# A change to a kernel

A Trainium2 kernel in Tile. Each change is traced through the code before it is run; then its result is given, and at the end why.

## The inputs

From the reference program:

~~~python
D_MODEL = 1024
BATCH = 1
SEQ = 1024
DEPTH = 2
DEC_BATCH = 1
DEC_SEQ = 64
PAST_LEN = 256
CHUNK = 64
N_MIXERS = 2
N_POOL = (DEPTH + 1) // 2
N_HGRN = DEPTH // 2
POOL_WINDOWS = (2, 4, 8, 16)
POOL_GROUPS = len(POOL_WINDOWS)
POOL_GW = D_MODEL // POOL_GROUPS
POOL_CACHE = min(max(POOL_WINDOWS) - 1, PAST_LEN)
HG_HEAD_DIM = 128
HG_HEADS = D_MODEL // HG_HEAD_DIM
D_FF = 2816
CONV_W = 3
EPS = 1e-6
kernel_name = 'pool_hgrn2_convffn_stream_step'
F32 = jnp.float32
_drawn_inputs = setup_inputs
def setup_inputs(seed: int = 0) -> dict:
    key = jax.random.key(seed)
    ks = jax.random.split(key, 18)
    n = jax.random.normal
    D, F = D_MODEL, D_FF
    return {
        'x_prompt': n(ks[0], (BATCH, SEQ, D), F32),
        'x_sample': n(ks[1], (DEC_BATCH, DEC_SEQ, D), F32),
        'state_pool': n(ks[2], (N_POOL, DEC_BATCH, POOL_CACHE, D), F32),
        'state_hgrn': 0.5 * n(ks[3], (N_HGRN, DEC_BATCH, HG_HEADS, HG_HEAD_DIM, HG_HEAD_DIM), F32),
        'state_ffn_conv': n(ks[4], (DEPTH, DEC_BATCH, CONV_W - 1, F), F32),
        'norm_mix_g': 1.0 + 0.02 * n(ks[5], (DEPTH, D), F32),
        'pool_w': n(ks[6], (N_POOL, POOL_GROUPS, POOL_GW, POOL_GW), F32) * POOL_GW ** -0.5,
        'pool_scale': 1.0 + 0.1 * n(ks[7], (N_POOL, D), F32),
        'hgrn_w_in': n(ks[8], (N_HGRN, D, 4 * D), F32) * D ** -0.5,
        'hgrn_lb_logits': 0.1 * n(ks[9], (DEPTH, D), F32),
        'hgrn_norm_g': 1.0 + 0.02 * n(ks[10], (N_HGRN, D), F32),
        'hgrn_w_out': n(ks[11], (N_HGRN, D, D), F32) * D ** -0.5,
        'norm_ffn_g': 1.0 + 0.02 * n(ks[12], (DEPTH, D), F32),
        'ffn_w_up': n(ks[13], (DEPTH, D, 2 * F), F32) * D ** -0.5,
        'ffn_conv_w': n(ks[14], (DEPTH, CONV_W, F), F32) * CONV_W ** -0.5,
        'ffn_conv_b': 0.01 * n(ks[15], (DEPTH, F), F32),
        'ffn_w_down': n(ks[16], (DEPTH, F, D), F32) * F ** -0.5,
        'norm_out_g': 1.0 + 0.02 * n(ks[17], (D,), F32),
    }
def setup_inputs(seed=0):
    import zlib
    import numpy as np
    out = dict(_drawn_inputs(seed))
    spreads = {}
    factors = {'hgrn_norm_g': 7.268, 'ffn_conv_b': 8.0, 'norm_out_g': 2.871}
    for name, (base, spread) in spreads.items():
        noise = np.random.default_rng([zlib.crc32(name.encode()), seed]).standard_normal(out[name].shape)
        drawn = base * np.exp(spread * noise) if base else spread * noise
        out[name] = __import__('jax').numpy.asarray(drawn.astype(out[name].dtype))
    for name, factor in factors.items():
        out[name] = (out[name] * factor).astype(out[name].dtype)
    return out
~~~

## The kernel

This version passes the check below. Parts that the changes do not touch are left out, as marked.

~~~python
from contextlib import ExitStack
import numpy as np
import concourse.bass as bass
import concourse.tile as tile
from concourse import mybir
# ... lines 6 to 11 stand in the diff
ALU = mybir.AluOpType
AX = mybir.AxisListType
P = 128
D = 1024
ND = 8
# ... lines 17 to 28 stand in the diff
PG_CB = PG_CW + 2 * 3 * NF
PG_HIST = PG_CB + 2 * NF
PG_N = PG_HIST + 2 * 2 * NF
@with_exitstack
def trunk_kernel(ctx: ExitStack, tc: tile.TileContext, xtok, xs_tok, hist_tok, xf, par, gmix, pw, winm, ident_in,
                 masks_in, w_up, w_dn, w_in, w_out, s0, y_out, npool, nhg, nconv):
    nc = tc.nc
    PSUM = bass.MemoryType.PSUM
    cons = ctx.enter_context(tc.tile_pool(name="cons", bufs=1))
    xp = ctx.enter_context(tc.tile_pool(name="xp", bufs=1))
    hnp = ctx.enter_context(tc.tile_pool(name="hnp", bufs=1))
# ... lines 40 to 45 stand in the diff
    def bankA(nm):
        return pA.tile([P, 512], F32, name=nm, tag="A")
    def bankB(nm):
        return pB.tile([P, 512], F32, name=nm, tag="B")
    queue = []
    loaded = {}
    def q_add(key, src):
        queue.append((key, src))
    nload = [0]
    def pump(upto_key=None, n=0):
        todo = n
        if upto_key is not None and upto_key not in loaded:
            while True:
                key, src = queue.pop(0)
                load(key, src)
                if key == upto_key:
                    break
        while todo > 0 and queue:
            key, src = queue.pop(0)
            load(key, src)
            todo -= 1
    def load(key, src):
        i = nload[0]
        nload[0] += 1
        raw = rawp.tile([P, D], F32, name=f"raw{i}", tag="raw")
        nc.sync.dma_start(raw, src)
        hi = wp.tile([P, D], F32R, name=f"whi{i}", tag="whi")
        lo = wp.tile([P, D], F32R, name=f"wlo{i}", tag="wlo")
        nc.scalar.copy(hi, raw)
        nc.gpsimd.tensor_tensor(lo, raw, hi.bitcast(F32), op=ALU.subtract)
        loaded[key] = (hi, lo)
    def get(key):
        if key not in loaded:
            pump(key)
        return loaded[key]
    def mm3(ps, w, wsl, a_hi, a_lo, first, last):
        nc.tensor.matmul(ps, w[0][:, wsl], a_hi, start=first, stop=False)
        nc.tensor.matmul(ps, w[0][:, wsl], a_lo, start=False, stop=False)
        nc.tensor.matmul(ps, w[1][:, wsl], a_hi, start=False, stop=last)
    def split(hi, lo, src, lo_eng):
        nc.scalar.copy(hi, src)
        lo_eng.tensor_tensor(lo, src, hi.bitcast(F32), op=ALU.subtract)
    def ffn_units(l, js):
        for j in js:
            q_add(("up", l, j), w_up[l, j])
            q_add(("up", l, NF + j), w_up[l, NF + j])
        for j in js:
            q_add(("dn", l, j), w_dn[l, j])
    groups = [[2 * i, 2 * i + 1] for i in range(10)] + [[20], [21]]
    q_add(("pw", 0), pw[0])
    q_add(("pw", 1), pw[1])
    for g in groups:
        ffn_units(0, g)
# ... lines 99 to 107 stand in the diff
    nc.scalar.dma_start(ident, ident_in)
    prm = cons.tile([P, PG_N], F32, name="prm")
    nc.scalar.dma_start(prm, par)
    masks = cons.tile([P, 6, NMAX], U8, name="masks")
    mraw = rawp.tile([P, D], F32, name="mraw", tag="raw")
    nc.scalar.dma_start(mraw[:, :6 * P], masks_in)
    for i in range(3):
        nc.gpsimd.tensor_copy(masks[:, :, i * P:(i + 1) * P], mraw[:, :6 * P].rearrange("p (l t) -> p l t", l=6))
    ncv = [cons.tile([P, NF, 4], F32, name=f"ncv{l}") for l in range(2)]
# ... lines 117 to 122 stand in the diff
        t = tiny.tile([P, 5, 16], F32, name=f"nt_{nm}", tag="newton")
        m, hm, y, a = (t[:, i, :nb] for i in range(4))
        inv = 1.0 / ss[1]
        nc.vector.tensor_scalar(m, ss[0], inv, EPS, op0=ALU.mult, op1=ALU.add)
        nc.vector.tensor_scalar(a.bitcast(I32), m.bitcast(I32), 1, None, op0=ALU.logical_shift_right)
        nc.vector.tensor_scalar(y.bitcast(I32), a.bitcast(I32), -1, 0x5F3759DF, op0=ALU.mult, op1=ALU.add)
        nc.vector.tensor_scalar(hm, m, -0.5, None, op0=ALU.mult)
        for _ in range(3):
            nc.vector.tensor_tensor(a, y, y, op=ALU.mult)
            nc.vector.tensor_tensor(a, a, hm, op=ALU.mult)
            nc.vector.scalar_tensor_tensor(y, a, 1.5, y, op0=ALU.add, op1=ALU.mult)
        return y
    def blocks(c):
        n = NCOL[c]
        return [(b * P, min(P, n - b * P)) for b in range((n + P - 1) // P)]
    def norm(c, gbase, nm, final=False):
        n = NCOL[c]
        acc = tmp.tile([P, NMAX], F32, name=f"acc_{nm}", tag="acc")
        for d in range(ND):
            if d == 0:
                nc.scalar.activation(acc[:, :n], x[c][:, 0, :], AF.Square)
            else:
                sq = tmp.tile([P, NMAX], F32, name=f"sq_{nm}{d}", tag="sq")
                nc.scalar.activation(sq[:, :n], x[c][:, d, :], AF.Square)
                nc.gpsimd.tensor_tensor(acc[:, :n], acc[:, :n], sq[:, :n], op=ALU.add)
        pt = bankB(f"nps_{nm}")
        blk = blocks(c)
        for i, (o, w) in enumerate(blk):
            nc.tensor.transpose(pt[:w, i * P:(i + 1) * P], acc[:, o:o + w], ident)
        ss = tiny.tile([P, 16], F32, name=f"ss_{nm}", tag="ss")
        full = sum(1 for _, w in blk if w == P)
        if full < len(blk):
            nc.gpsimd.memset(ss[:, :len(blk)], 1.0)
        nc.vector.tensor_reduce(ss[:, :full], pt[:, :full * P].rearrange("p (b f) -> p b f", f=P), axis=AX.X, op=ALU.add)
        for i, (o, w) in enumerate(blk):
            if w < P:
                nc.vector.tensor_reduce(ss[:w, i:i + 1], pt[:w, i * P:(i + 1) * P], axis=AX.X, op=ALU.add)
        r = rstd((ss[:, :len(blk)], D), len(blk), nm)
        pr = bankB(f"nr_{nm}")
        for i, (o, w) in enumerate(blk):
            nc.tensor.transpose(pr[:, o:o + w], r[:w, i:i + 1].to_broadcast([w, P]), ident[:w, :w])
        for d in range(ND):
            t = tmp.tile([P, NMAX], F32, name=f"hn_{nm}{d}", tag="t", bufs=3)
            nc.vector.scalar_tensor_tensor(t[:, :n], x[c][:, d, :], col(gbase, d), pr[:, :n], op0=ALU.mult, op1=ALU.mult)
            if final:
# ... lines 168 to 229 stand in the diff
                pe = bankA(f"pe{c}{e}")
                for kt in range(2):
                    wsl = slice((g % 2) * 512 + kt * 256 + (e % 2) * P, (g % 2) * 512 + kt * 256 + (e % 2) * P + P)
                    mm3(pe[:, :n], w2, wsl, hn_hi[c][:, 2 * g + kt, :], hn_lo[c][:, 2 * g + kt, :], kt == 0, kt == 1)
# ... lines 234 to 242 stand in the diff
                npmt, nsmp = CH[c][1:]
                wg, wv = get(("up", l, j)), get(("up", l, NF + j))
                pg = bankA(f"pg{l}_{j}_{c}")
                pv = bankA(f"pv{l}_{j}_{c}")
# ... lines 247 to 253 stand in the diff
                    prev = gext[(j, c - 1)]
                    nc.gpsimd.tensor_copy(ge[:, 0:2], prev[:, NMAX:NMAX + 2])
                gext[(j, c)] = ge
                nc.scalar.copy(ge[:, 2:2 + npmt], pg[:, :npmt])
                wd = n
                if nsmp:
                    hb = PG_HIST + (l * NF + j) * 2
                    nc.gpsimd.tensor_copy(ge[:, npmt + 2:npmt + 4], prm[:, hb:hb + 2])
                    nc.scalar.copy(ge[:, npmt + 4:npmt + 4 + nsmp], pg[:, npmt:n])
                    wd = n + 2
                    nc.gpsimd.tensor_copy(ncv[l][:, j, 0:2], ge[:, npmt:npmt + 2])
# ... lines 265 to 289 stand in the diff
                        for jj, j in enumerate(js):
                            up(j, jj, c, hid[c])
                        if last:
                            down(js, c, hid[c])
                            after(c)
                else:
                    for jj, j in enumerate(js):
                        for c in range(3):
                            up(j, jj, c, hid[c])
                if not last:
                    for c in range(3):
                        down(js, c, hid[c])
            nc.scalar.dma_start(nconv[l], ncv[l])
    ffn(0, lambda c: norm(c, PG_MIX1, f"m1{c}"))
    lbt = cons.tile([P, 6, ND], F32, name="lbt")
    lg = prm[:, PG_L0:PG_L0 + 16].rearrange("p (a b) -> p a b", a=2)
    nc.vector.tensor_tensor(lbt[:, 0], lg[:, 0], lg[:, 1], op=ALU.max)
    nc.vector.tensor_tensor(lbt[:, 1], lg[:, 0], lbt[:, 0], op=ALU.subtract)
    nc.vector.tensor_tensor(lbt[:, 2], lg[:, 1], lbt[:, 0], op=ALU.subtract)
    nc.scalar.activation(lbt[:, 1:3], lbt[:, 1:3], AF.Exp)
    nc.vector.tensor_tensor(lbt[:, 3], lbt[:, 1], lbt[:, 2], op=ALU.add)
    nc.vector.reciprocal(lbt[:, 3], lbt[:, 3])
    nc.vector.tensor_tensor(lbt[:, 1], lbt[:, 1], lbt[:, 3], op=ALU.mult)
    nc.vector.tensor_tensor(lbt[:, 2], lbt[:, 2], lbt[:, 3], op=ALU.mult)
# ... lines 314 to 483 stand in the diff
    for g, win in enumerate(WINS):
        for t in range(TW):
            for s in range(t - win + 1, t + 1):
                wm[s + 15, 0, g, t] += np.float32(1.0 / win)
                if s >= 0:
                    wm[s, 1, g, t] += np.float32(1.0 / min(win, t + 1))
                if t < NS:
                    wm[s if s >= 0 else NS + 15 + s, 2, g, t] += np.float32(1.0 / win)
            wm[t + 15, 0, g, t] -= np.float32(1.0)
            wm[t, 1, g, t] -= np.float32(1.0)
            if t < NS:
                wm[t, 2, g, t] -= np.float32(1.0)
    return wm
def _masks():
# ... lines 498 to 500 left out
    for lev in range(6):
        h = 1 << lev
        out[:, lev] = (s // (2 * h) == t // (2 * h)) & (s % (2 * h) < h) & (t % (2 * h) >= h)
    return out.reshape(P, 6 * P)
def kernel(x_prompt, x_sample, state_pool, state_hgrn, state_ffn_conv, norm_mix_g, pool_w, pool_scale, hgrn_w_in,
# ... lines 506 to 509 left out
    A = np.ascontiguousarray
# ... lines 511 to 520 left out
    par = np.concatenate(
        [cols(np.asarray(a)) for a in (norm_mix_g[0], norm_mix_g[1], norm_ffn_g[0], norm_ffn_g[1], norm_out_g,
                                       pool_scale[0], hgrn_norm_g[0], hgrn_lb_logits[0], hgrn_lb_logits[1])]
        + [cols(cw[l, i]) for l in range(2) for i in range(3)]
        + [cols(cb[l]) for l in range(2)]
        + [hist[l].reshape(2, NF, P).transpose(2, 1, 0).reshape(P, 2 * NF) for l in range(2)], axis=1)
    wup = np.asarray(ffn_w_up).reshape(2, ND, P, 2 * NF, P).transpose(0, 3, 2, 1, 4).reshape(2, 2 * NF, P, D)
    wdn = np.asarray(ffn_w_down).reshape(2, NF, P, D)
    win = np.asarray(hgrn_w_in)[0].reshape(ND, P, 4, H, P).transpose(2, 3, 1, 0, 4).reshape(4, H, P, D)
    wout = np.asarray(hgrn_w_out)[0].reshape(H, P, D)
    pwl = np.asarray(pool_w)[0].reshape(2, 2, 2, P, 256).transpose(0, 3, 1, 2, 4).reshape(2, P, D)
    ins = {
        "xtok": xp, "xs_tok": xs, "hist_tok": np.asarray(state_pool)[0, 0],
        "xf0": xft[:, :, 0:384], "xf1": xft[:, :, 384:768], "xf2": xft[:, :, 768:1088],
        "par": par, "gmix": np.asarray(norm_mix_g)[0:1], "pw": pwl, "winm": _window_matrices(),
        "ident": np.eye(P, dtype=np.float32), "masks": _masks(),
# ... lines 537 to 543 stand in the diff
    y = [out(f"y{c}_out", (P, ND, NCOL[c])) for c in range(3)]
    npool = out("npool_out", (2, 15, D))
    nhg = out("nhg_out", (2, H, P, P))
    ncv = out("ncv_out", (2, P, NF, 4))
    i = lambda k: ap[k + "_in"]
    with _tile.TileContext(nc) as tc:
        trunk_kernel(tc, i("xtok"), i("xs_tok"), i("hist_tok"), [i("xf0"), i("xf1"), i("xf2")], i("par"), i("gmix"),
                     i("pw"), i("winm"), i("ident"), i("masks"), i("w_up"), i("w_dn"), i("w_in"), i("w_out"), i("s0"),
                     y, npool, nhg, ncv)
    res = _run(nc, [ins], core_ids=[0]).results[0]
    yt = np.concatenate([res[f"y{c}_out"] for c in range(3)], axis=2).transpose(2, 1, 0).reshape(SEQ + NS, D)
    npl = res["npool_out"]
    nh = res["nhg_out"]
    nv = res["ncv_out"].reshape(2, P, NF, 2, 2).transpose(3, 0, 4, 2, 1).reshape(2, 2, 1, 2, NF * P)
    return (A(yt[:SEQ])[None], A(yt[SEQ:])[None], A(npl[0])[None, None], A(npl[1])[None, None],
            A(nh[0])[None, None], A(nh[1])[None, None], A(nv[0]), A(nv[1]))
~~~

## The check

Each version is built for the chip and then run in the instruction-level simulator with its race detector on. The run must end, and the outputs must be finite and agree with the reference within bounds. A version can fail by a data race, a semaphore race, a deadlock, NaN or inf, wrong values, a read of memory that it has not written, or a refusal by the build. The simulator fills memory that was never written with NaN and refuses most reads of bytes that still belong to an earlier tile. Tile gives a tile its slot at its first write; tiles of one tag take their slots in the order in which the code first writes them, while other ready work may be reordered; a deadlock over slots is found when the kernel is built.

## Change 1, to the kernel above

~~~diff
--- before.py
+++ after.py
@@ -6,6 +6,7 @@
 from concourse._compat import with_exitstack
 F32 = mybir.dt.float32
 F32R = mybir.dt.float32r
+BF16 = mybir.dt.bfloat16
 I32 = mybir.dt.int32
 U8 = mybir.dt.uint8
 AF = mybir.ActivationFunctionType
@@ -17,12 +18,14 @@
 NF = 22
 H = 8
 EPS = 1e-6
+LATS = (1.3, 0.8, 1.6, 5.0, 1.5, 2.5)
 SEQ = 1024
 NS = 64
 CH = [(0, 384, 0), (384, 384, 0), (768, 256, 64)]
 NCOL = [a + b for _, a, b in CH]
 NMAX = 384
 TW = 96
+SLOT = NMAX + 4
 WINS = (2, 4, 8, 16)
 PG_MIX0, PG_MIX1, PG_FFN0, PG_FFN1, PG_OUT, PG_PSC, PG_GN, PG_L0, PG_L1 = (8 * i for i in range(9))
 PG_CW = 72
@@ -40,6 +43,7 @@
     rawp = ctx.enter_context(tc.tile_pool(name="rawp", bufs=2))
     wp = ctx.enter_context(tc.tile_pool(name="wp", bufs=5))
     tmp = ctx.enter_context(tc.tile_pool(name="tmp", bufs=2))
+    wk = ctx.enter_context(tc.tile_pool(name="wk", bufs=1))
     tiny = ctx.enter_context(tc.tile_pool(name="tiny", bufs=2))
     pA = ctx.enter_context(tc.tile_pool(name="pA", bufs=4, space=PSUM))
     pB = ctx.enter_context(tc.tile_pool(name="pB", bufs=4, space=PSUM))
@@ -99,9 +103,7 @@
     for h in range(H):
         for k in range(4):
             q_add(("in", h, k), w_in[k, h])
-        if h > 0:
-            q_add(("out", h - 1), w_out[h - 1])
-    q_add(("out", H - 1), w_out[H - 1])
+        q_add(("out", h), w_out[h])
     for g in groups:
         ffn_units(1, g)
     ident = cons.tile([P, P], F32, name="ident")
@@ -117,6 +119,8 @@
     x = [xp.tile([P, ND, NCOL[c]], F32, name=f"x{c}") for c in range(3)]
     hn_hi = [hnp.tile([P, ND, NCOL[c]], F32R, name=f"hnhi{c}") for c in range(3)]
     hn_lo = [hnp.tile([P, ND, NCOL[c]], F32R, name=f"hnlo{c}") for c in range(3)]
+    def slot(nm, tag, bufs=1, dt=F32, w=SLOT):
+        return wk.tile([P, w], dt, name=nm, tag=tag, bufs=bufs)
     def col(base, i):
         return prm[:, base + i:base + i + 1]
     def rstd(ss, nb, nm):
@@ -168,62 +172,54 @@
                 nc.sync.dma_start(y_out[c][:, d, :], t[:, :n])
             else:
                 split(hn_hi[c][:, d, :], hn_lo[c][:, d, :], t[:, :n], nc.vector)
-    pump(n=2)
     with ExitStack() as ps_ctx:
         sp = ps_ctx.enter_context(tc.tile_pool(name="sp", bufs=1))
-        xtp = ps_ctx.enter_context(tc.tile_pool(name="xtp", bufs=5))
         gB = sp.tile([P, D], F32, name="gB")
         wm = sp.tile([P, 3, 4, TW], F32, name="wm")
-        loads = []
+        toks = []
         for c, (t0, npmt, nsmp) in enumerate(CH):
             lst = [(t, min(TW, t0 + npmt - t)) for t in range(t0, t0 + npmt, TW)]
-            loads.append(lst + ([(-1, NS)] if nsmp else []))
-        def xload(t, w):
-            xt = xtp.tile([P, D], F32, name=f"xt{t}", tag="xt")
+            toks.append(lst + ([(-1, NS)] if nsmp else []))
+        def token_tile(c, o, t, w):
+            xt = sp.tile([P, D], F32, name=f"xt{t}", tag="xt", bufs=3)
             if t < 0:
-                rows = NS
+                rows, k, var = NS, NS + 15, 2
                 nc.sync.dma_start(xt[:NS], xs_tok)
-                nc.sync.dma_start(xt[NS:NS + 15], hist_tok)
-            elif t == 0:
-                rows = w
-                nc.sync.dma_start(xt[:rows], xtok[0:w])
-            else:
-                rows = w + 15
-                nc.sync.dma_start(xt[:rows], xtok[t - 15:t + w])
-            return xt, rows
-        first = True
+                nc.sync.dma_start(xt[NS:k], hist_tok)
+            else:
+                rows, var = (w, 1) if t == 0 else (w + 15, 0)
+                k = rows
+                nc.sync.dma_start(xt[:rows], xtok[t + w - rows:t + w])
+            if t == 0:
+                nc.scalar.dma_start(gB, gmix.to_broadcast([P, D]))
+                nc.scalar.dma_start(wm, winm)
+            ss = tiny.tile([P, 16], F32, name=f"pss{t}", tag="ss")
+            nc.gpsimd.memset(ss[:, :1], 1.0)
+            junk = sp.tile([P, D], BF16, name=f"junk{t}", tag="junk")
+            nc.scalar.activation(junk[:rows], xt[:rows], AF.Square, accum_out=ss[:rows, 0:1])
+            r = rstd((ss[:, :1], D), 1, f"p{t}")
+            nc.vector.scalar_tensor_tensor(xt[:rows], xt[:rows], r[:rows, 0:1], gB[:rows], op0=ALU.mult, op1=ALU.mult)
+            if t == SEQ - 64:
+                nc.scalar.dma_start(npool[0], xt[64:79])
+            if t < 0:
+                nc.scalar.dma_start(npool[1], xt[49:64])
+            for half in range(2):
+                ds_ = slice(4 * half, 4 * half + 4)
+                pd = bankB(f"pd{t}_{half}")
+                for i in range(4):
+                    d = 4 * half + i
+                    nc.tensor.matmul(pd[:, i * w:(i + 1) * w], xt[:k, d * P:(d + 1) * P], wm[:k, var, d // 2, :w], start=True, stop=True)
+                pv = pd[:, :4 * w].rearrange("p (d t) -> p d t", t=w)
+                split(hn_hi[c][:, ds_, o:o + w], hn_lo[c][:, ds_, o:o + w], pv, nc.vector)
         for c in range(3):
             n = NCOL[c]
-            toks = []
-            for t, w in loads[c]:
-                xt, rows = xload(t, w)
-                toks.append((t, w, xt, rows))
-            if first:
-                nc.sync.dma_start(gB, gmix.to_broadcast([P, D]))
-                nc.sync.dma_start(wm, winm)
-                first = False
+            o = 0
+            for t, w in toks[c]:
+                token_tile(c, o, t, w)
+                o += w
+            if c == 0:
+                pump(n=2)
             nc.sync.dma_start(x[c], xf[c])
-            ss = tiny.tile([P, 16], F32, name=f"pss{c}", tag="ss")
-            nc.gpsimd.memset(ss, 1.0)
-            for i, (t, w, xt, rows) in enumerate(toks):
-                junk = xtp.tile([P, D], F32, name=f"junk{t}", tag="junk", bufs=1)
-                nc.scalar.activation(junk[:rows], xt[:rows], AF.Square, accum_out=ss[:rows, i:i + 1])
-            r = rstd((ss[:, :len(toks)], D), len(toks), f"p{c}")
-            for i, (t, w, xt, rows) in enumerate(toks):
-                nc.vector.scalar_tensor_tensor(xt[:rows], xt[:rows], r[:rows, i:i + 1], gB[:rows], op0=ALU.mult, op1=ALU.mult)
-                if t == SEQ - 64:
-                    nc.scalar.dma_start(npool[0], xt[64:79])
-                if t < 0:
-                    nc.scalar.dma_start(npool[1], xt[49:64])
-            for d in range(ND):
-                pd = bankB(f"pd{c}{d}")
-                o = 0
-                for t, w, xt, rows in toks:
-                    k = rows + 15 if t < 0 else rows
-                    var = 2 if t < 0 else (1 if t == 0 else 0)
-                    nc.tensor.matmul(pd[:, o:o + w], xt[:k, d * P:(d + 1) * P], wm[:k, var, d // 2, :w], start=True, stop=True)
-                    o += w
-                split(hn_hi[c][:, d, :], hn_lo[c][:, d, :], pd[:, :n], nc.vector)
             for e in range(ND):
                 g = e // 2
                 w2 = get(("pw", g // 2))
@@ -234,9 +230,7 @@
                 nc.vector.scalar_tensor_tensor(x[c][:, e, :], pe[:, :n], col(PG_PSC, e), x[c][:, e, :], op0=ALU.mult, op1=ALU.add)
             norm(c, PG_FFN0, f"f0{c}")
     def ffn(l, after):
-        with ExitStack() as fctx:
-            hp = fctx.enter_context(tc.tile_pool(name=f"hid{l}", bufs=1))
-            fp = fctx.enter_context(tc.tile_pool(name=f"ftmp{l}", bufs=2))
+        if True:
             gext = {}
             def up(j, jj, c, hid):
                 n = NCOL[c]
@@ -247,7 +241,7 @@
                 for ps, w in ((pg, wg), (pv, wv)):
                     for kt in range(ND):
                         mm3(ps[:, :n], w, slice(kt * P, kt * P + P), hn_hi[c][:, kt, :], hn_lo[c][:, kt, :], kt == 0, kt == ND - 1)
-                ge = fp.tile([P, NMAX + 4], F32, name=f"ge{l}_{j}_{c}", tag="ge", bufs=3)
+                ge = slot(f"ge{l}_{j}_{c}", "ge", 2)
                 if c == 0:
                     nc.gpsimd.memset(ge[:, 0:2], 0.0)
                 else:
@@ -265,25 +259,26 @@
                     nc.gpsimd.tensor_copy(ncv[l][:, j, 2:4], ge[:, npmt + 2 + nsmp:npmt + 4 + nsmp])
                 cw = [PG_CW + (l * 3 + i) * NF + j for i in range(3)]
                 cb = PG_CB + l * NF + j
-                t = fp.tile([P, NMAX + 2], F32, name=f"cv{l}_{j}_{c}", tag="cv")
+                t = slot(f"cv{l}_{j}_{c}", "cv", 2)
                 nc.scalar.activation(t[:, :wd], ge[:, 2:2 + wd], AF.Identity, bias=prm[:, cb:cb + 1], scale=prm[:, cw[2]:cw[2] + 1])
                 nc.vector.scalar_tensor_tensor(t[:, :wd], ge[:, 0:wd], prm[:, cw[0]:cw[0] + 1], t[:, :wd], op0=ALU.mult, op1=ALU.add)
                 nc.vector.scalar_tensor_tensor(t[:, :wd], ge[:, 1:1 + wd], prm[:, cw[1]:cw[1] + 1], t[:, :wd], op0=ALU.mult, op1=ALU.add)
                 nc.scalar.activation(t[:, :wd], t[:, :wd], AF.Silu)
-                hr = fp.tile([P, NMAX], F32, name=f"hr{l}_{j}_{c}", tag="hr")
+                hr = slot(f"hr{l}_{j}_{c}", "hr", 2)
                 nc.vector.tensor_tensor(hr[:, :npmt], t[:, :npmt], pv[:, :npmt], op=ALU.mult)
                 if nsmp:
                     nc.vector.tensor_tensor(hr[:, npmt:n], t[:, npmt + 2:n + 2], pv[:, npmt:n], op=ALU.mult)
-                split(hid[0][:, jj, :n], hid[1][:, jj, :n], hr[:, :n], nc.vector)
+                hid[jj] = (slot(f"hh{l}_{j}_{c}", f"hh{c}", 2, F32R, n), slot(f"hl{l}_{j}_{c}", f"hl{c}", 2, F32R, n))
+                split(hid[jj][0], hid[jj][1], hr[:, :n], nc.vector)
             def down(js, c, hid):
                 n = NCOL[c]
                 for d in range(ND):
                     pd = bankB(f"dn{l}_{js[0]}_{c}_{d}")
                     for jj, j in enumerate(js):
-                        mm3(pd[:, :n], get(("dn", l, j)), slice(d * P, d * P + P), hid[0][:, jj, :n], hid[1][:, jj, :n], jj == 0, jj == len(js) - 1)
+                        mm3(pd[:, :n], get(("dn", l, j)), slice(d * P, d * P + P), hid[jj][0], hid[jj][1], jj == 0, jj == len(js) - 1)
                     nc.vector.tensor_tensor(x[c][:, d, :], x[c][:, d, :], pd[:, :n], op=ALU.add)
             for gi, js in enumerate(groups):
-                hid = [[hp.tile([P, 2, NCOL[c]], F32R, name=f"hid{l}_{gi}_{c}_{k}", tag=f"hid{c}_{k}") for k in range(2)] for c in range(3)]
+                hid = [{}, {}, {}]
                 last = gi == len(groups) - 1
                 if gi == 0 or last:
                     for c in range(3):
@@ -314,170 +309,231 @@
     nc.vector.tensor_tensor(lbt[:, 4], lbt[:, 1], lbt[:, 2], op=ALU.add)
     nc.vector.tensor_tensor(lbt[:, 4], lbt[:, 4], lbt[:, 1], op=ALU.subtract)
     nc.vector.tensor_scalar(lbt[:, 5], lbt[:, 4], -1.0, 1.0, op0=ALU.mult, op1=ALU.add)
-    with ExitStack() as hctx:
-        gp = hctx.enter_context(tc.tile_pool(name="gp", bufs=1))
-        def buf(nm, tag, bufs=1, dt=F32, w=NMAX):
-            return gp.tile([P, w], dt, name=nm, tag=tag, bufs=bufs)
-        S = {}
-        og = {}
-        def proj(h, c):
-            n = NCOL[c]
-            out = []
-            for k in range(4):
-                ps = bankA(f"pj{h}_{c}_{k}")
-                w = get(("in", h, k))
-                for kt in range(ND):
-                    mm3(ps[:, :n], w, slice(kt * P, kt * P + P), hn_hi[c][:, kt, :], hn_lo[c][:, kt, :], kt == 0, kt == ND - 1)
-                out.append(ps)
-                if k == 0:
-                    q = buf(f"q{h}_{c}", "q", 2)
-                    nc.scalar.activation(q[:, :n], ps[:, :n], AF.Sigmoid)
-                    nc.vector.tensor_tensor(q[:, :n], q[:, :n], ps[:, :n], op=ALU.mult)
-                elif k == 1:
-                    f = buf(f"f{h}_{c}", "f", 2)
-                    kk = buf(f"k{h}_{c}", "k", 2)
-                    nc.scalar.activation(f[:, :n], ps[:, :n], AF.Sigmoid)
-                    nc.scalar.activation(kk[:, :n], ps[:, :n], AF.Sigmoid, scale=-1.0)
-                    nc.gpsimd.tensor_scalar(f[:, :n], f[:, :n], lbt[:, 5, h:h + 1], lbt[:, 4, h:h + 1], op0=ALU.mult, op1=ALU.add)
-                    nc.gpsimd.tensor_scalar(kk[:, :n], kk[:, :n], lbt[:, 5, h:h + 1], 1.0, op0=ALU.mult, op1=ALU.mult)
-                elif k == 2:
-                    v = buf(f"v{h}_{c}", "v")
-                    nc.scalar.copy(v[:, :n], ps[:, :n])
+    gp = ctx.enter_context(tc.tile_pool(name="gp", bufs=1, reuse_waits="tile"))
+    def buf(nm, tag, bufs=2, w=NMAX):
+        return gp.tile([P, w], F32, name=nm, tag=tag, bufs=bufs)
+    S = {}
+    def mmc(n, passes=1):
+        return passes * (n / 2.4 + 2.5) / 1e3
+    def proj(h, c):
+        n = NCOL[c]
+        out = {}
+        for k in range(4):
+            ps = bankA(f"pj{h}_{c}_{k}")
+            w = get(("in", h, k))
+            for kt in range(ND):
+                mm3(ps[:, :n], w, slice(kt * P, kt * P + P), hn_hi[c][:, kt, :], hn_lo[c][:, kt, :], kt == 0, kt == ND - 1)
+                if kt < ND - 1:
+                    yield mmc(n, 3)
+            if k == 0:
+                q = buf(f"q{h}_{c}", "q")
+                nc.scalar.activation(q[:, :n], ps[:, :n], AF.Sigmoid)
+                nc.vector.tensor_tensor(q[:, :n], q[:, :n], ps[:, :n], op=ALU.mult)
+                out["q"] = q
+            elif k == 1:
+                f = buf(f"f{h}_{c}", "f")
+                kk = buf(f"k{h}_{c}", "k")
+                nc.scalar.activation(f[:, :n], ps[:, :n], AF.Sigmoid)
+                nc.scalar.activation(kk[:, :n], ps[:, :n], AF.Sigmoid, scale=-1.0)
+                nc.gpsimd.tensor_scalar(f[:, :n], f[:, :n], lbt[:, 5, h:h + 1], lbt[:, 4, h:h + 1], op0=ALU.mult, op1=ALU.add)
+                nc.gpsimd.tensor_scalar(kk[:, :n], kk[:, :n], lbt[:, 5, h:h + 1], 1.0, op0=ALU.mult, op1=ALU.mult)
+                qq = buf(f"qq{h}_{c}", "qq")
+                nc.gpsimd.tensor_tensor(qq[:, :n], q[:, :n], f[:, :n], op=ALU.mult)
+                so = CH[c][1]
+                tp = buf(f"tp{h}_{c}", "tp")
+                tl = [f[:, :n]]
+                o = 0
+                for lev in range(7):
+                    m = (n if lev < 6 else so) >> (lev + 1)
+                    pv_ = tl[-1][:, :2 * m].rearrange("p (m two) -> p m two", two=2)
+                    nc.vector.tensor_tensor(tp[:, o:o + m], pv_[:, :, 0], pv_[:, :, 1], op=ALU.mult)
+                    tl.append(tp[:, o:o + m])
+                    o += m
+                out.update(k=kk, qq=qq, tl=tl)
+            elif k == 2:
+                v = slot(f"v{h}_{c}", "cv", 2)
+                nc.scalar.copy(v[:, :n], ps[:, :n])
+                out["v"] = v
+            else:
+                gt = buf(f"gt{h}_{c}", "gt")
+                nc.scalar.activation(gt[:, :n], ps[:, :n], AF.Sigmoid)
+                nc.vector.tensor_tensor(gt[:, :n], gt[:, :n], ps[:, :n], op=ALU.mult)
+                out["gt"] = gt
+            yield mmc(n, 3)
+        return out
+    def core(h, c, pr):
+        q, kk, qq, tl, v, gt = (pr[i] for i in ("q", "k", "qq", "tl", "v", "gt"))
+        n = NCOL[c]
+        blk = blocks(c)
+        full = sum(1 for _, w in blk if w == P)
+        smp = full < len(blk)
+        so = full * P
+        nb = len(blk)
+        nm = f"{h}_{c}"
+        def to_tokens(dst, src, nm2):
+            pt = bankB(nm2)
+            for i, (o, w) in enumerate(blk):
+                nc.tensor.transpose(pt[:w, i * P:(i + 1) * P], src[:, o:o + w], ident)
+            nc.scalar.copy(dst[:, :full * P], pt[:, :full * P])
+            if smp:
+                nc.scalar.copy(dst[:NS, so:so + P], pt[:NS, so:so + P])
+        at = buf(f"at{nm}", "at")
+        def prod(kt_, qt_, h0, nm2):
+            ps = bankB(nm2)
+            for i, (o, w) in enumerate(blk):
+                if h0 >= w:
+                    continue
+                if 2 * h0 >= w:
+                    nc.tensor.matmul(ps[:w - h0, o + h0:o + w], kt_[:, o:o + w - h0], qt_[:, o + h0:o + w], start=True, stop=True)
+                elif w == P and h0 >= 16:
+                    nc.tensor.matmul(ps[:w, o + h0:o + w], kt_[:, o:o + w], qt_[:, o + h0:o + w], start=True, stop=True)
                 else:
-                    gt = buf(f"gt{h}_{c}", "gt", 2)
-                    nc.scalar.activation(gt[:, :n], ps[:, :n], AF.Sigmoid)
-                    nc.vector.tensor_tensor(gt[:, :n], gt[:, :n], ps[:, :n], op=ALU.mult)
-            return q, f, kk, v, gt
-        def core(h, c, q, f, kk, v, gt):
-            n = NCOL[c]
-            blk = blocks(c)
-            full = sum(1 for _, w in blk if w == P)
-            smp = full < len(blk)
-            so = full * P
-            nm = f"{h}_{c}"
-            ptv = bankB(f"ptv{nm}")
-            for i, (o, w) in enumerate(blk):
-                nc.tensor.transpose(ptv[:w, i * P:(i + 1) * P], v[:, o:o + w], ident)
-            vt = buf(f"vt{nm}", "vt", 2)
-            nc.scalar.copy(vt[:, :full * P], ptv[:, :full * P])
-            if smp:
-                nc.scalar.copy(vt[:NS, so:so + P], ptv[:NS, so:so + P])
-            tp = buf(f"tp{nm}", "tp", 2)
-            tl = [f[:, :n]]
-            o = 0
-            for lev in range(7):
-                m = (n if lev < 6 else so) >> (lev + 1)
-                pv_ = tl[-1][:, :2 * m].rearrange("p (m two) -> p m two", two=2)
-                nc.vector.tensor_tensor(tp[:, o:o + m], pv_[:, :, 0], pv_[:, :, 1], op=ALU.mult)
-                tl.append(tp[:, o:o + m])
-                o += m
-            at = buf(f"at{nm}", "at", 2)
-            def prod(kt_, qt_, h0, nm2):
-                ps = bankB(nm2)
-                for i, (o, w) in enumerate(blk):
-                    if h0 >= w:
-                        continue
-                    if 2 * h0 >= w:
-                        nc.tensor.matmul(ps[:w - h0, o + h0:o + w], kt_[:, o:o + w - h0], qt_[:, o + h0:o + w], start=True, stop=True)
-                    elif w == P and h0 >= 16:
-                        nc.tensor.matmul(ps[:w, o + h0:o + w], kt_[:, o:o + w], qt_[:, o + h0:o + w], start=True, stop=True)
-                    else:
-                        nc.tensor.matmul(ps[:w, o:o + w], kt_[:, o:o + w], qt_[:, o:o + w], start=True, stop=True)
-                return ps
-            p0 = prod(kk, q, 0, f"pl{nm}_d")
-            nc.vector.tensor_tensor(at[:, :so].rearrange("p (b t) -> p b t", t=P), p0[:, :so].rearrange("p (b t) -> p b t", t=P),
-                                    ident.unsqueeze(1).to_broadcast([P, full, P]), op=ALU.mult)
-            if smp:
-                nc.vector.tensor_tensor(at[:NS, so:n], p0[:NS, so:n], ident[:NS, :NS], op=ALU.mult)
-            qq = buf(f"qq{nm}", "qq")
-            nc.gpsimd.tensor_tensor(qq[:, :n], q[:, :n], f[:, :n], op=ALU.mult)
-            for lev in range(7):
-                hh = 1 << lev
-                w = n if lev < 6 else so
-                pl = prod(kk, qq, hh, f"pl{nm}_{lev}")
-                def sec(a, lo_, hi_):
-                    return a[:, lo_:hi_].rearrange("p (m two h) -> p m two h", two=2, h=hh)[:, :, 1, :]
-                if lev < 6:
-                    nc.vector.copy_predicated(sec(at, 0, so), sec(masks[:, lev, :], 0, so), sec(pl, 0, so))
-                    if smp and lev < 5:
-                        nc.vector.copy_predicated(sec(at[:NS], so, n), sec(masks[:NS, lev, :], so, n), sec(pl[:NS], so, n))
-                    elif smp:
-                        nc.scalar.copy(at[:hh, so + hh:n], pl[:hh, so + hh:n])
+                    nc.tensor.matmul(ps[:w, o:o + w], kt_[:, o:o + w], qt_[:, o:o + w], start=True, stop=True)
+            return ps
+        p0 = prod(kk, q, 0, f"pl{nm}_d")
+        nc.vector.tensor_tensor(at[:, :so].rearrange("p (b t) -> p b t", t=P), p0[:, :so].rearrange("p (b t) -> p b t", t=P),
+                                ident.unsqueeze(1).to_broadcast([P, full, P]), op=ALU.mult)
+        if smp:
+            nc.vector.tensor_tensor(at[:NS, so:n], p0[:NS, so:n], ident[:NS, :NS], op=ALU.mult)
+        yield nb * mmc(P, 4), 0.0
+        vt = buf(f"vt{nm}", "vt")
+        for lev in range(7):
+            hh = 1 << lev
+            w = n if lev < 6 else so
+            pl = prod(kk, qq, hh, f"pl{nm}_{lev}")
+            m = w // (2 * hh)
+            tv = tl[lev][:, :2 * m].rearrange("p (m two) -> p m two", two=2)
+            qv = qq[:, :w].rearrange("p (m two h) -> p m two h", two=2, h=hh)
+            kv = kk[:, :w].rearrange("p (m two h) -> p m two h", two=2, h=hh)
+            nc.vector.tensor_tensor(qv[:, :, 1, :], qv[:, :, 1, :], tv[:, :, 0].unsqueeze(2).to_broadcast([P, m, hh]), op=ALU.mult)
+            nc.gpsimd.tensor_tensor(kv[:, :, 0, :], kv[:, :, 0, :], tv[:, :, 1].unsqueeze(2).to_broadcast([P, m, hh]), op=ALU.mult)
+            def sec(a, lo_, hi_):
+                return a[:, lo_:hi_].rearrange("p (m two h) -> p m two h", two=2, h=hh)[:, :, 1, :]
+            if lev < 6:
+                nc.vector.copy_predicated(sec(at, 0, so), sec(masks[:, lev, :], 0, so), sec(pl, 0, so))
+                if smp and lev < 5:
+                    nc.vector.copy_predicated(sec(at[:NS], so, n), sec(masks[:NS, lev, :], so, n), sec(pl[:NS], so, n))
+                elif smp:
+                    nc.scalar.copy(at[:hh, so + hh:n], pl[:hh, so + hh:n])
+            else:
+                nc.scalar.copy(sec(at[:hh], 0, so), sec(pl[:hh], 0, so))
+            yield nb * mmc(P, 4), LAT_LEVEL
+            if lev == 0:
+                to_tokens(vt, v, f"ptv{nm}")
+                yield nb * 0.109, 0.0
+        kt = slot(f"kt{nm}", "hr", 2)
+        to_tokens(kt, kk, f"ptk{nm}")
+        yield nb * 0.109, LAT_COPY
+        pu = bankB(f"pu{nm}")
+        old = []
+        for i, (o, w) in enumerate(blk):
+            fs = slice(i * P, (i + 1) * P)
+            nc.tensor.matmul(pu[:, fs], kt[:w, fs], vt[:w, fs], start=True, stop=True)
+        for i, (o, w) in enumerate(blk):
+            fs = slice(i * P, (i + 1) * P)
+            cur = S[h] if w == P else S[("s", h)]
+            old.append(cur)
+            new = gp.tile([P, P], F32, name=f"S{nm}_{i}", tag="S", bufs=5)
+            if cur is None:
+                nc.vector.tensor_copy(new, pu[:, fs])
+            else:
+                tot = tl[7][:, i:i + 1] if w == P else tl[6][:, 2 * i:2 * i + 1]
+                nc.vector.scalar_tensor_tensor(new, cur, tot, pu[:, fs], op0=ALU.mult, op1=ALU.add)
+            if w == P:
+                S[h] = new
+                if o + CH[c][0] + P == SEQ:
+                    nc.sync.dma_start(nhg[0, h], new)
+            else:
+                nc.sync.dma_start(nhg[1, h], new)
+        yield nb * mmc(P, 4), LAT_STATE
+        po = bankB(f"po{nm}")
+        ss = tiny.tile([P, 16], F32, name=f"gss{nm}", tag="gss")
+        nc.gpsimd.memset(ss[:, :4], 1.0)
+        junk = gp.tile([P, P], BF16, name=f"gj{nm}", tag="gj")
+        for i, (o, w) in enumerate(blk):
+            fs = slice(i * P, (i + 1) * P)
+            nc.tensor.matmul(po[:w, fs], at[:w, o:o + w], vt[:w, fs], start=True, stop=old[i] is None)
+            if old[i] is not None:
+                nc.tensor.matmul(po[:w, fs], qq[:, o:o + w], old[i], start=False, stop=True)
+        for i, (o, w) in enumerate(blk):
+            fs = slice(i * P, (i + 1) * P)
+            nc.scalar.activation(junk[:w], po[:w, fs], AF.Square, accum_out=ss[:w, i:i + 1])
+        r = rstd((ss[:, :nb], P), nb, f"g{nm}")
+        os_ = slot(f"os{nm}", "ge", 2)
+        for i, (o, w) in enumerate(blk):
+            fs = slice(i * P, (i + 1) * P)
+            nc.scalar.activation(os_[:w, fs], po[:w, fs], AF.Copy, scale=r[:w, i:i + 1])
+        yield nb * mmc(P, 8), LAT_RMS
+        pto = bankB(f"pto{nm}")
+        for i, (o, w) in enumerate(blk):
+            nc.tensor.transpose(pto[:, o:o + w], os_[:w, i * P:(i + 1) * P], ident[:w, :w])
+        ogr = slot(f"ogr{nm}", "hr", 2)
+        nc.vector.scalar_tensor_tensor(ogr[:, :n], pto[:, :n], col(PG_GN, h), gt[:, :n], op0=ALU.mult, op1=ALU.mult)
+        oh = slot(f"ogh{nm}", f"hh{c}", 2, F32R, n)
+        ol = slot(f"ogl{nm}", f"hl{c}", 2, F32R, n)
+        split(oh, ol, ogr[:, :n], nc.vector)
+        yield nb * 0.109, 0.0
+        return oh, ol
+    def outp(h, c, og):
+        n = NCOL[c]
+        w = get(("out", h))
+        for d in range(ND):
+            ps = bankA(f"op{h}_{c}_{d}")
+            mm3(ps[:, :n], w, slice(d * P, d * P + P), og[0], og[1], True, True)
+            nc.vector.tensor_tensor(x[c][:, d, :], x[c][:, d, :], ps[:, :n], op=ALU.add)
+            yield mmc(n, 3)
+    LAT_LEVEL, LAT_COPY, LAT_STATE, LAT_RMS, LAT_START, LAT_OG = LATS
+    class Run:
+        def __init__(self, gen, ready, what):
+            self.gen, self.ready, self.what, self.value, self.done = gen, ready, what, None, False
+        def step(self):
+            try:
+                return next(self.gen)
+            except StopIteration as e:
+                self.value, self.done = e.value, True
+                return None
+    todo = [(h, c) for h in range(H) for c in range(3)]
+    cores, outs = [], []
+    main = None
+    now = 0.0
+    with tc.manual_schedule(engines={mybir.EngineType.PE}):
+        while todo or main or cores or outs:
+            ready = [r for r in cores if r.ready <= now][:1]
+            if not ready:
+                if outs and outs[0].ready <= now:
+                    ready = outs[:1]
+                elif main or (todo and len(cores) < 2):
+                    if main is None:
+                        h, c = todo.pop(0)
+                        if c == 0:
+                            st = gp.tile([P, P], F32, name=f"S0_{h}", tag="S0", bufs=2)
+                            nc.sync.dma_start(st, s0[h])
+                            S[h] = None
+                            S[("s", h)] = st
+                        main = Run(proj(h, c), now, ("proj", h, c))
+                    ready = [main]
                 else:
-                    nc.scalar.copy(sec(at[:hh], 0, so), sec(pl[:hh], 0, so))
-                m = w // (2 * hh)
-                tv = tl[lev][:, :2 * m].rearrange("p (m two) -> p m two", two=2)
-                qv = qq[:, :w].rearrange("p (m two h) -> p m two h", two=2, h=hh)
-                kv = kk[:, :w].rearrange("p (m two h) -> p m two h", two=2, h=hh)
-                nc.vector.tensor_tensor(qv[:, :, 1, :], qv[:, :, 1, :], tv[:, :, 0].unsqueeze(2).to_broadcast([P, m, hh]), op=ALU.mult)
-                nc.gpsimd.tensor_tensor(kv[:, :, 0, :], kv[:, :, 0, :], tv[:, :, 1].unsqueeze(2).to_broadcast([P, m, hh]), op=ALU.mult)
-            ptk = bankB(f"ptk{nm}")
-            for i, (o, w) in enumerate(blk):
-                nc.tensor.transpose(ptk[:w, i * P:(i + 1) * P], kk[:, o:o + w], ident)
-            kt = buf(f"kt{nm}", "kt")
-            nc.scalar.copy(kt[:, :full * P], ptk[:, :full * P])
-            if smp:
-                nc.scalar.copy(kt[:NS, so:so + P], ptk[:NS, so:so + P])
-            pu = bankB(f"pu{nm}")
-            po = bankB(f"po{nm}")
-            ss = tiny.tile([P, 16], F32, name=f"gss{nm}", tag="gss")
-            nc.gpsimd.memset(ss[:, :4], 1.0)
-            junk = buf(f"gj{nm}", "gj", 1, F32, P)
-            for i, (o, w) in enumerate(blk):
-                fs = slice(i * P, (i + 1) * P)
-                nc.tensor.matmul(pu[:, fs], kt[:w, fs], vt[:w, fs], start=True, stop=True)
-                cur = S[h] if w == P else S[("s", h)]
-                nc.tensor.matmul(po[:w, fs], at[:w, o:o + w], vt[:w, fs], start=True, stop=cur is None)
-                if cur is not None:
-                    nc.tensor.matmul(po[:w, fs], qq[:, o:o + w], cur, start=False, stop=True)
-                new = gp.tile([P, P], F32, name=f"S{nm}_{i}", tag="S", bufs=3)
-                if cur is None:
-                    nc.vector.tensor_copy(new, pu[:, fs])
+                    now = min(r.ready for r in cores + outs)
+                    continue
+            r = ready[0]
+            got = r.step()
+            kind, h, c = r.what
+            if not r.done:
+                if kind == "core":
+                    now += got[0]
+                    r.ready = now + got[1]
                 else:
-                    tot = tl[7][:, i:i + 1] if w == P else tl[6][:, 2 * i:2 * i + 1]
-                    nc.vector.scalar_tensor_tensor(new, cur, tot, pu[:, fs], op0=ALU.mult, op1=ALU.add)
-                if w == P:
-                    S[h] = new
-                    if o + CH[c][0] + P == SEQ:
-                        nc.scalar.dma_start(nhg[0, h], new)
-                else:
-                    nc.scalar.dma_start(nhg[1, h], new)
-                nc.scalar.activation(junk[:w], po[:w, fs], AF.Square, accum_out=ss[:w, i:i + 1])
-            r = rstd((ss[:, :len(blk)], P), len(blk), f"g{nm}")
-            os_ = buf(f"os{nm}", "os")
-            for i, (o, w) in enumerate(blk):
-                fs = slice(i * P, (i + 1) * P)
-                nc.scalar.activation(os_[:w, fs], po[:w, fs], AF.Copy, scale=r[:w, i:i + 1])
-            pto = bankB(f"pto{nm}")
-            for i, (o, w) in enumerate(blk):
-                nc.tensor.transpose(pto[:, o:o + w], os_[:w, i * P:(i + 1) * P], ident[:w, :w])
-            ogr = buf(f"ogr{nm}", "ogr")
-            nc.vector.scalar_tensor_tensor(ogr[:, :n], pto[:, :n], col(PG_GN, h), gt[:, :n], op0=ALU.mult, op1=ALU.mult)
-            oh = buf(f"ogh{nm}", f"ogh{c}", 1, F32R, n)
-            ol = buf(f"ogl{nm}", f"ogl{c}", 1, F32R, n)
-            split(oh, ol, ogr[:, :n], nc.vector)
-            og[(h, c)] = (oh, ol)
-        def outp(h, c):
-            n = NCOL[c]
-            w = get(("out", h))
-            oh, ol = og[(h, c)]
-            for d in range(ND):
-                ps = bankA(f"op{h}_{c}_{d}")
-                mm3(ps[:, :n], w, slice(d * P, d * P + P), oh, ol, True, True)
-                nc.vector.tensor_tensor(x[c][:, d, :], x[c][:, d, :], ps[:, :n], op=ALU.add)
-        for h in range(H):
-            st = gp.tile([P, P], F32, name=f"S0_{h}", tag="S0", bufs=2)
-            nc.sync.dma_start(st, s0[h])
-            S[h] = None
-            S[("s", h)] = st
-            for c in range(3):
-                r_ = proj(h, c)
-                core(h, c, *r_)
-                if h > 0:
-                    outp(h - 1, c)
-        for c in range(3):
-            outp(H - 1, c)
-            norm(c, PG_FFN1, f"f1{c}")
+                    now += got
+            elif kind == "proj":
+                cores.append(Run(core(h, c, r.value), now + LAT_START, ("core", h, c)))
+                main = None
+            elif kind == "core":
+                cores.remove(r)
+                outs.append(Run(outp(h, c, r.value), now + LAT_OG, ("out", h, c)))
+            else:
+                outs.remove(r)
+                if h == H - 1:
+                    norm(c, PG_FFN1, f"f1{c}")
     ffn(1, lambda c: norm(c, PG_OUT, f"o{c}", final=True))
 def _window_matrices():
     wm = np.zeros((P, 3, 4, TW), np.float32)
@@ -537,7 +593,7 @@
         "w_up": wup, "w_dn": wdn, "w_in": win, "w_out": wout, "s0": np.asarray(state_hgrn)[0, 0],
     }
     ins = {k + "_in": A(v) for k, v in ins.items()}
-    nc = _bacc.Bacc("TRN2", target_bir_lowering=False, num_devices=1)
+    nc = _bacc.Bacc("TRN2", target_bir_lowering=False, num_devices=1, dynamic_dma_scratch_size=1024)
     ap = {k: nc.dram_tensor(k, v.shape, mybir.dt.from_np(v.dtype), kind="ExternalInput").ap() for k, v in ins.items()}
     def out(name, shape):
         return nc.dram_tensor(name, shape, F32, kind="ExternalOutput").ap()
~~~

### Trace

1. Hunks in order.
 - Imports and constants: `BF16`, `LATS`, `SLOT = NMAX + 4`.
 - Pools: a new `wk` pool with bufs=1.
 - Queue: `("out", h)` now follows `("in", h, 0..3)` of the same head.
 - `slot()` helper: tiles of `wk` with an explicit tag and bufs.
 - Pooling block: `token_tile`, tag `xt` bufs=3, bf16 `junk`, one `pss` per token tile, `pd` holding four d blocks; `pump(n=2)` moved.
 - `ffn`: the pools `hid{l}` and `ftmp{l}` go. `ge` becomes `slot(..., "ge", 2)`, where it had `bufs=3`. `cv` and `hr` keep two. `hid` becomes per-j tiles under `hh{c}`/`hl{c}`, two each.
 - HGRN block: generators `proj`, `core`, `outp` driven by a hand-made PE order; tags `q f k qq tp gt at vt` with two slots, `S` five, `S0` two; `cv`, `hr`, `ge`, `hh`, `hl` shared with the FFN.
 - Builder: `dynamic_dma_scratch_size=1024`.

2. Pooling block. For c=0 the token tiles are 0, 96, 192, 288, each w=96. For c=2 they are 768, 864, 960 (w=64), then -1 (w=64), so `o` runs 0, 96, 192, 256 and ends at 320 = NCOL[2]. At t=960 rows = 79 and `xt[64:79]` lies inside the written rows. For t=-1, `k` = 79, with rows 0..63 from `xs_tok` and 64..78 from `hist_tok`. `pd` uses 4·96 = 384 fp32, inside one bank of 512. `gB` and `wm` are written at t==0, before the normalizing multiply and the matmul that read them. `ss[:, :1]` is set to 1.0 before the accumulator writes `ss[:rows, 0:1]`, so `rstd` reads no unwritten row. Could three `xt` slots jam? Every read of a tile is emitted inside its own `token_tile` call, so the fourth waits only on earlier work. Closed.

3. Weight queue. `wp` holds five pairs. During head h these are `in(h,0..3)` and `out(h)`. `in(h+1,0)` needs the slot of `in(h,0)`, last used in `proj(h,2)`, which is emitted before `proj(h+1,0)`. If `out(h)` was not yet loaded, `pump` pops it first. Closed by `queue.pop(0)`.

4. SBUF space, per partition in bytes. `x` 34816; `hn` 69632; `raw` 8192; `wp` 40960; `cons` (ident 512, prm 1344, masks 2304, ncv 704, lbt 192) 5056; `tmp` 7·1536 = 10752; `tiny` 896; `wk` 6·1552 + 4·1088·4 = 9312 + 17408 = 26720. The sum is 197024. `gp` adds 16·1536 + 2560 + 1024 + 256 = 28416, giving 225440. The Trainium skill's SBUF page gives 224 KiB = 229376 active bytes; if the scratch argument means 1024 bytes per partition, 228352 remain. The sum fits by 2912, so small roundings fit too. `sp` (4096 + 4608 + 12288 + 2048 = 23040) is closed before `gp` opens and is smaller. No refusal for space follows, provided the scratch argument means that.

5. FFN slots, `cv`, `hr`, `hh`, `hl`. `hh0` takes two tiles per group of two j. The next group's first write to `hh0` comes after `down(js, 0, hid[0])` is emitted. `cv` and `hr` are read only inside their own `up`. These close.

6. FFN slots, `ge`. The tile outlives its `up`: `gext[(j, c)] = ge` keeps it, and the next chunk runs `prev = gext[(j, c - 1)]` and `nc.gpsimd.tensor_copy(ge[:, 0:2], prev[:, NMAX:NMAX + 2])`. How many are alive at once? The middle groups go j outer, c inner: `ge(j,0)`, then `ge(j,1)` reads it, then `ge(j,2)` reuses the first slot. Two slots are enough there.

7. Group 0 goes the other way. `if gi == 0 or last:` is true for gi=0, `js = [0, 1]`, and the loop is `for c in range(3):` around `for jj, j in enumerate(js): up(j, jj, c, hid[c])`. By hand:
 - `up(0,0,c=0)`: `ge0_0_0` first written by the memset, slot 1 of 2. Its columns 384..385 still have a reader to come.
 - `up(1,1,c=0)`: `ge0_1_0`, slot 2 of 2. Its reader is still to come.
 - `up(0,0,c=1)`: `ge0_0_1` needs a slot at its first write. Both are held.

 What would free one? `ge0_0_0` is released after its last accessor, which is the copy into `ge0_0_1[:, 0:2]`. That copy writes `ge0_0_1`, so it cannot issue without the slot it is meant to free. `ge0_1_0` is released after the copy into `ge0_1_1`, a later tile of the same tag, which cannot be first written before `ge0_0_1`.

8. Can reordering open it? The scalar copy `nc.scalar.copy(ge[:, 2:2 + npmt], pg[:, :npmt])` could be the first writer instead, but it needs the same slot. Could something end the first tile early? Every other reader of `ge0_0_0` (the Identity activation and the two `scalar_tensor_tensor` lines) can finish, but the history copy remains. With the former `bufs=3` the third slot served `ge0_0_1`, the copy ran, and `ge0_0_0` was freed for `ge0_1_1`; three is exactly what this order needs. The tag's count is explicit: `"ge", 2` reaches `wk.tile(..., bufs=bufs)`. Nothing else holds or frees slots of `ge` before FFN 0, since `os_` comes later. The cycle is closed on every schedule.

9. The HGRN driver, briefly. `main` starts only with `len(cores) < 2` and a finished main joins `cores`, so main plus cores never exceeds two; two slots for `q`, `k`, `qq`, `at`, `vt` suffice. `kt` is last read at the `pu` matmuls, before its own `ogr` takes an `hr` slot, so at most two of that tag are alive. Within one core `os_` is read by `pto` before the core ends, so two `ge` slots are enough there. `pu` matmuls of a core have disjoint columns and nothing accumulates across them; each `po` block's accumulating matmul follows its own start directly, so no other group's start falls between. How `manual_schedule` and `reuse_waits="tile"` act inside the builder is not shown; nothing found here rests on it.

10. Weighing. The only certain fault is the `ge` count: the first FFN group, at c=1, asks for a third live tile of a two-slot tag, and the copy that would release the oldest one is itself a write into the tile that waits. It depends on no timing and lies in layer 0, before any HGRN code. Space is tight but adds up. The forecast is a slot deadlock, reported while the kernel is built.

Verdict before the run: it deadlocks (chance of passing: 4 in 100).

### Result

The version deadlocked.

~~~text
DeadlockException: Deadlock detected!
Tile gss0_2_9048 (needed by I-9049, InstMemset from kernel.py::451) is waiting for a slot of tag 'gss' of pool 'tiny' (bufs=2); all of that tag's slots are held by gss0_0_8476, gss0_1_8718.
Tile S0_2_9712 (needed by I-9713, InstDMACopy from kernel.py::510) is waiting for a slot of tag 'S0' of pool 'gp' (bufs=2); all of that tag's slots are held by S0_0_8130, S0_1_8809.
Tile whi7_1413 (needed by I-1415, InstTensorCopy from kernel.py::78) is waiting for a slot of tag 'whi' of pool 'wp' (bufs=5); all of that tag's slots are held by whi2_985, whi3_991, whi4_1061, whi5_1067, whi6_1404.
Tile raw9_1611 (needed by I-1612, InstDMACopy from kernel.py::75) is waiting for a slot of tag 'raw' of pool 'rawp' (bufs=2); all of that tag's slots are held by raw7_1411, raw8_1605.
Tile ge0_0_1_1185 (needed by I-1186, InstTensorCopy from kernel.py::249) is waiting for a slot of tag 'ge' of pool 'wk' (bufs=2); all of that tag's slots are held by ge0_0_0_1045, ge0_1_0_1121.
Tile pg0_0_2_1263 (needed by I-1265, InstMatmult from kernel.py::86) is waiting for a slot of tag 'A' of pool 'pA' (bufs=4); all of that tag's slots are held by pg0_0_1_1135, pg0_1_1_1199, pv0_0_1_1136, pv0_1_1_1200.
Tile dn0_0_0_4_1445 (needed by I-1446, InstMatmult from kernel.py::86) is waiting for a slot of tag 'B' of pool 'pB' (bufs=4); all of that tag's slots are held by dn0_0_0_0_1401, dn0_0_0_1_1421, dn0_0_0_2_1429, dn0_0_0_3_1437.
If the tiles on a line above must be live at the same time, raise bufs= for their tag or give some of them another tag.
  line 605, in kernel: with _tile.TileContext(nc) as tc:
~~~

## Trying a fix

Steps 6 to 8 found it: the message's waiting tile ge0_0_1, with tag 'ge' (bufs=2) held by ge0_0_0 and ge0_1_0, is their cycle. A third slot restores what group 0 needs; `os_` shares that tag, so its count must agree.

~~~diff
--- before.py
+++ after.py
@@ -242,5 +242,5 @@
                     for kt in range(ND):
                         mm3(ps[:, :n], w, slice(kt * P, kt * P + P), hn_hi[c][:, kt, :], hn_lo[c][:, kt, :], kt == 0, kt == ND - 1)
-                ge = slot(f"ge{l}_{j}_{c}", "ge", 2)
+                ge = slot(f"ge{l}_{j}_{c}", "ge", 3)
                 if c == 0:
                     nc.gpsimd.memset(ge[:, 0:2], 0.0)
@@ -460,5 +460,5 @@
             nc.scalar.activation(junk[:w], po[:w, fs], AF.Square, accum_out=ss[:w, i:i + 1])
         r = rstd((ss[:, :nb], P), nb, f"g{nm}")
-        os_ = slot(f"os{nm}", "ge", 2)
+        os_ = slot(f"os{nm}", "ge", 3)
         for i, (o, w) in enumerate(blk):
             fs = slice(i * P, (i + 1) * P)
~~~

With three slots `ge0_0_1` gets its place, its history copy releases `ge0_0_0`, and `ge0_1_1` follows; FFN 1 has the same order. The extra 1552 bytes bring step 4's sum to 226992, against 228352 if the scratch takes 1024 per partition, so rounding still fits. The risk is a fault hidden behind this one: a slot cycle or a wrong value in the hand-ordered HGRN block, where `S` has five slots. A pass is likely. Chance of passing: 82 in 100.

The patched version passed the check.

The run confirms that three slots of `ge` end the deadlock, and it showed no second fault; the patched version was not run on a chip. The patch cures the fault for the check and adds no ordering. It gives up the change's saving of one `ge` slot, 1552 bytes per partition. That `os_` "must agree" is not proven, since no run tested its line alone.

## Why change 1 failed

The rule is that a tile keeps its slot until its last access, and a new tile of the tag needs a slot at its first write. It comes from the way Tile hands out slots. Before the change `bufs=3` gave chunk 1 of group 0 a place for its first tile, so the history copy could run and free the oldest one.

On a chip. The build stops while the instructions are being ordered, so no program exists and nothing reaches a chip.

The trace in hindsight. Step 7 decided it. Step 8 showed that another first writer would need the same slot, and that nothing releases the first tile earlier. Step 4 rested on a guess about the scratch argument. Its sum recounts to 225440 bytes, and the patched version, which adds 1552 bytes for the third slot, builds, so the doubt whether the pools fit is settled. Step 9 left `manual_schedule` and `reuse_waits="tile"` open; the patched version keeps both and passes. No second fault showed.

To carry over. When a change lowers the slot count of a tag whose tile is read again by a later call, count the live tiles in every loop order that the code uses: here chunk-outer with two j needs three, while j-outer needs two. Check whether the access that frees a held slot itself writes a tile of the tag that waits, or depends on such a tile.
